# A change to a kernel

A Trainium2 kernel in Tile. Each change is traced through the code before it is run; then its result is given, and at the end why.

## The inputs

From the reference program:

~~~python
D_MODEL = 2048
BATCH = 1
SEQ = 256
DEPTH = 1
HEAD_DIM_A = 64
HQ_A = 16
HKV_A = 4
GQA_GROUP = HQ_A // HKV_A
WINDOW = 128
ROPE_THETA = 10000.0
H_B = 4
DK_B = D_MODEL // 2 // H_B
DV_B = D_MODEL // H_B
GK_RANK = 16
GK_NORMALIZER = 16.0
CHUNK = 64
D_FF = ((8 * D_MODEL // 3 + 255) // 256) * 256
CONV_WIDTH = 3
EPS = 1e-6
Q_A = HQ_A * HEAD_DIM_A
KV_A = HKV_A * HEAD_DIM_A
QK_B = H_B * DK_B
V_B = H_B * DV_B
SPLIT_SIZES = (Q_A, KV_A, KV_A, QK_B, QK_B, V_B, GK_RANK, V_B, D_MODEL, D_MODEL)
IN_COLS = sum(SPLIT_SIZES)
kernel_name = "hybrid_swa_gla_convffn_block"
_drawn_inputs = setup_inputs
def setup_inputs(seed: int = 0) -> dict:
    key = jax.random.key(seed)
    ks = jax.random.split(key, 24)
    def nrm(k, shape, scale):
        return jax.random.normal(k, shape, jnp.float32) * scale
    L, D = DEPTH, D_MODEL
    return {
        "x": nrm(ks[0], (BATCH, SEQ, D), 1.0),
        "c": nrm(ks[1], (BATCH, D), 1.0),
        "positions": jnp.broadcast_to(jnp.arange(SEQ, dtype=jnp.int32), (BATCH, SEQ)),
        "w_mod": nrm(ks[2], (L, D, 6 * D), 0.5 * D ** -0.5),
        "b_mod": nrm(ks[3], (L, 6 * D), 0.02),
        "mix_norm_pre": 1.0 + nrm(ks[4], (L, D), 0.02),
        "mix_norm_post": 1.0 + nrm(ks[5], (L, D), 0.02),
        "w_in": nrm(ks[6], (L, D, IN_COLS), D ** -0.5),
        "attn_sinks": nrm(ks[7], (L, HQ_A), 0.5),
        "w_gk_up": nrm(ks[8], (L, GK_RANK, QK_B), GK_RANK ** -0.5),
        "b_gk": nrm(ks[9], (L, QK_B), 0.1),
        "gla_norm": 1.0 + nrm(ks[10], (L, DV_B), 0.02),
        "w_branch_attn": nrm(ks[11], (L, Q_A, D), Q_A ** -0.5),
        "w_branch_gla": nrm(ks[12], (L, V_B, D), V_B ** -0.5),
        "w_out": nrm(ks[13], (L, D, D), D ** -0.5),
        "ffn_norm_pre": 1.0 + nrm(ks[14], (L, D), 0.02),
        "ffn_norm_post": 1.0 + nrm(ks[15], (L, D), 0.02),
        "w_up": nrm(ks[16], (L, D, 2 * D_FF), D ** -0.5),
        "conv_w": nrm(ks[17], (L, CONV_WIDTH, 2 * D_FF), CONV_WIDTH ** -0.5),
        "conv_b": nrm(ks[18], (L, 2 * D_FF), 0.02),
        "w_down": nrm(ks[19], (L, D_FF, D), D_FF ** -0.5),
    }
def setup_inputs(seed=0):
    import zlib
    import numpy as np
    out = dict(_drawn_inputs(seed))
    spreads = {}
    factors = {'mix_norm_pre': 5.344,
     'mix_norm_post': 8.0,
     'attn_sinks': 200.0,
     'b_gk': 4.575,
     'gla_norm': 8.0,
     'ffn_norm_pre': 20.514,
     'ffn_norm_post': 93.373,
     'conv_b': 22.205}
    for name, (base, spread) in spreads.items():
        noise = np.random.default_rng([zlib.crc32(name.encode()), seed]).standard_normal(out[name].shape)
        drawn = base * np.exp(spread * noise) if base else spread * noise
        out[name] = jnp.asarray(drawn.astype(out[name].dtype))
    for name, factor in factors.items():
        out[name] = (out[name] * factor).astype(out[name].dtype)
    return out
~~~

## The kernel

This version passes the check below. Parts that the changes do not touch are left out, as marked.

~~~python
from contextlib import ExitStack
import numpy as np
import concourse.bass as bass
import concourse.tile as tile
from concourse import mybir
from concourse._compat import with_exitstack
F32 = mybir.dt.float32
F32R = mybir.dt.float32r
I32 = mybir.dt.int32
AF = mybir.ActivationFunctionType
ALU = mybir.AluOpType
AX = mybir.AxisListType
ET = mybir.EngineType
P = 128
D = 2048
KC = D // P
TOK = 256
EPS = 1e-6
NFF = 44
NG = 22
HW = 1024
C_ID, C_INV, C_MASK, C_SCAN = 0, 128, 160, 416
C_END = 672
V_BMOD, V_PRE1, V_POST1, V_PRE2, V_POST2, V_BGK, V_SINK = 0, 96, 112, 128, 144, 160, 168
V_END = 184
W_GN, W_CW, W_CB = 0, 512, 512 + 264
W_END = 512 + 352
@with_exitstack
def block_kernel(ctx: ExitStack, tc: tile.TileContext, x, cvec, pos, idn, cst, vec, vec2, gmask,
# ... lines 30 to 32 left out
    const = ctx.enter_context(tc.tile_pool(name="const", bufs=1))
    big = ctx.enter_context(tc.tile_pool(name="big", bufs=1))
    rawp = ctx.enter_context(tc.tile_pool(name="rawp", bufs=4))
    hip = ctx.enter_context(tc.tile_pool(name="hip", bufs=3))
    lop = ctx.enter_context(tc.tile_pool(name="lop", bufs=3))
    tmp = ctx.enter_context(tc.tile_pool(name="tmp", bufs=6))
    sgp = ctx.enter_context(tc.tile_pool(name="sgp", bufs=3))
    vbp = ctx.enter_context(tc.tile_pool(name="vbp", bufs=2))
    sm = ctx.enter_context(tc.tile_pool(name="sm", bufs=4))
    psp = ctx.enter_context(tc.tile_pool(name="psp", bufs=1, space=bass.MemoryType.PSUM))
    def bank(i):
        return psp.tile([P, 512], F32, name=f"ps{i}", tag=f"b{i}")
    def region(tag, shape, name, dt=F32):
        return big.tile(shape, dt, name=name, tag=tag)
    def t2k():
        return tmp.tile([P, 512], F32, name="t2k", tag="t2k")
    def small(n, tag):
        return sm.tile([P, n], F32, name=tag, tag=tag)
    S = {}
    ident = const.tile([P, P], F32, name="ident")
    ccol = const.tile([P, KC], F32, name="ccol")
    nc.sync.dma_start(out=ccol, in_=cvec)
    nc.sync.dma_start(out=ident, in_=idn)
    xh = region("A", [P, 2, D], "xh")
    for t in range(2):
        for q in range(2):
            nc.sync.dma_start(out=xh[:, t, q * HW:(q + 1) * HW], in_=x[t][:, q * HW:(q + 1) * HW])
    vc = const.tile([P, V_END], F32, name="vc")
    posi = const.tile([P, 2], I32, name="posi")
    cs = const.tile([P, C_END - P], F32, name="cs")
    vc2 = const.tile([P, W_END], F32, name="vc2")
    gm = const.tile([P, P], I32, name="gm")
    auxb = [const.tile([P, HW], F32, name=f"aux{i}") for i in range(3)]
    sqj = auxb[2][:, 768:].bitcast(mybir.dt.bfloat16)
    def late_consts():
        nc.sync.dma_start(out=vc2[:, W_CW:], in_=vec2[:, W_CW:])
        nc.sync.dma_start(out=cs, in_=cst[:, P:])
        nc.sync.dma_start(out=gm, in_=gmask)
        nc.sync.dma_start(out=posi, in_=pos)
    def cc(o, n):
        return cs[:, o - P:o - P + n]
    onec = const.tile([P, 1], F32, name="onec")
    nc.gpsimd.memset(onec, 1.0)
    modc = const.tile([P, 96], F32, name="modc")
    acol = const.tile([P, 32], F32, name="acol")
    gcol = const.tile([P, 32], F32, name="gcol")
    mhalf = const.tile([P, 4], F32, name="mhalf")
    nc.gpsimd.memset(mhalf, -0.5)
    hx = region("H", [P, KC, 2, TOK], "h", F32R)
    h_hi, h_lo = hx[:, :, 0], hx[:, :, 1]
    def rstd_of(ss, n, denom):
        ms = small(n, f"ms{n}")
        nc.vector.tensor_scalar(out=ms, in0=ss, scalar1=1.0 / denom, scalar2=EPS, op0=ALU.mult, op1=ALU.add)
        rs = small(n, f"rs{n}")
        nc.gpsimd.tensor_tensor(rs, ms, mhalf[:, :n], op=ALU.pow)
        return rs
    def diag_of(rs):
        dg = sgp.tile([P, P], F32, name="diag", tag="diag", bufs=2)
        nc.vector.tensor_scalar(out=dg, in0=ident, scalar1=rs, scalar2=None, op0=ALU.mult)
        return dg
    cact = region("cact", [P, D], "cact")
    bf1 = region("BF", [P, 2, KC, TOK], "bf1")
    xnT = bf1[:, 0]
    junk = bf1[:, 1].rearrange("p (t c) k -> p t (c k)", t=2)
    head = ExitStack()
    head.enter_context(tc.manual_schedule(engines={ET.DVE, ET.Activation}))
    nc.scalar.activation(ccol, ccol, AF.Silu)
    nc.scalar.dma_start(out=vc, in_=vec)
    cps = []
    for n in range(4):
        ps = bank((2, 6, 3, 7)[n])
        for j in range(4):
            nc.tensor.transpose(ps[:, j * P:(j + 1) * P], ccol[:, 4 * n + j:4 * n + j + 1].to_broadcast([P, P]), ident)
        cps.append(ps)
    ssx = [small(2, "ssx") for _ in range(2)]
    def c_copy(n):
        nc.scalar.copy(cact[:, n * 512:(n + 1) * 512], cps[n])
    def square_v(t, q):
        xs = xh[:, t, q * HW:(q + 1) * HW]
        nc.vector.scalar_tensor_tensor(out=junk[:, t, q * HW:(q + 1) * HW], in0=xs, scalar=1.0, in1=xs,
                                       op0=ALU.mult, op1=ALU.mult, accum_out=ssx[t][:, q:q + 1])
    def rstd_x(t):
        ssy = small(1, "ssy")
        nc.vector.tensor_tensor(ssy, ssx[t][:, 0:1], ssx[t][:, 1:2], op=ALU.add)
        return rstd_of(ssy, 1, float(D))
    c_copy(0)
    square_v(0, 0)
    nc.scalar.activation(junk[:, 0, HW:], xh[:, 0, HW:], AF.Square, accum_out=ssx[0][:, 1:2])
    for n in range(1, 4):
        c_copy(n)
    rs = rstd_x(0)
    square_v(1, 0)
    nc.scalar.activation(junk[:, 1, HW:], xh[:, 1, HW:], AF.Square, accum_out=ssx[1][:, 1:2])
    dg0 = diag_of(rs)
    rs = rstd_x(1)
    for q in range(2):
        xs = xh[:, 1, q * HW:(q + 1) * HW]
        nc.vector.tensor_scalar(out=xs, in0=xs, scalar1=rs, scalar2=None, op0=ALU.mult)
    bw = modc[:, 16:32]
    nc.vector.scalar_tensor_tensor(out=bw, in0=vc[:, V_BMOD + 16:V_BMOD + 32], scalar=1.0,
                                   in1=vc[:, V_PRE1:V_PRE1 + 16], op0=ALU.add, op1=ALU.mult)
    def x_transposes(t, qs=range(4)):
        for q in qs:
            pt = bank((0, 4, 1, 5, 2, 6, 3, 7)[4 * t + q])
            for j in range(4):
                xc = xh[:, t, (4 * q + j) * P:(4 * q + j + 1) * P]
                if t == 0:
                    nc.tensor.matmul(out=pt[:, j * P:(j + 1) * P], lhsT=xc, rhs=dg0, start=True, stop=True)
                else:
                    nc.tensor.transpose(pt[:, j * P:(j + 1) * P], xc, ident)
            nc.scalar.copy(xnT[:, 4 * q:4 * q + 4, t * P:(t + 1) * P], pt.rearrange("p (c t) -> p c t", c=4))
    items, aux = [], []
    n_parts = [0]
    def aux_half(pos, **kw):
        aux.append(dict(pos=pos, **kw))
    def mod_halves(idx, post=None):
        it = {}
        return [dict(kind="mod", src=wM[idx], it=it, idx=idx, half=h, post=post) for h in range(2)]
    def bias_halves(c):
        return [dict(kind="bias", src=wS[c], c=c, half=h) for h in range(2)]
    def spread(halves, lo, hi):
        for i, a in enumerate(halves):
            aux_half(lo + i * (hi - lo) // len(halves), **a)
    def w_item(src, n, mm, side=1, hold=None):
        items.append(dict(kind="w", src=src, n=n, mm=mm, side=side, hold=hold))
        n_parts[0] += -(-n // HW)
    def mod_proc(a, half, raw):
        idx, it = a["idx"], a["it"]
        if half == 0:
            it["acc"] = small(2, "macc")
        acc = it["acc"]
        nc.vector.scalar_tensor_tensor(out=raw, in0=raw, scalar=1.0, in1=cact[:, half * HW:(half + 1) * HW],
                                       op0=ALU.mult, op1=ALU.mult, accum_out=acc[:, half:half + 1])
        if idx < 32:
            c = idx % 16
            w, b, o = (1.0, vc[:, V_BMOD + c:V_BMOD + c + 1], modc) if idx < 16 else (vc[:, V_PRE1 + c:V_PRE1 + c + 1], bw[:, c:c + 1], acol)
            o = o[:, c:c + 1]
            nc.scalar.activation(o, acc[:, half:half + 1], AF.Identity, scale=w, bias=o if half else b)
            if half:
                a["post"]()
            return
        if half == 0:
            return
        nc.vector.scalar_tensor_tensor(out=modc[:, idx:idx + 1], in0=acc[:, 0:1], scalar=acc[:, 1:2],
                                       in1=vc[:, V_BMOD + idx:V_BMOD + idx + 1], op0=ALU.add, op1=ALU.add)
        if a["post"]:
            a["post"]()
    def bias_proc(a, half, raw):
        c = a["c"]
        sh = modc[:, c:c + 1]
        if c == 0 and half == 0:
            S["E"] = region("E", [P, 2, D], "bias_v")
        acc = S["E"][:, 0, half * HW:(half + 1) * HW]
        if c == 0:
            nc.vector.tensor_scalar(out=acc, in0=raw, scalar1=sh, scalar2=None, op0=ALU.mult)
        else:
            nc.vector.scalar_tensor_tensor(out=acc, in0=raw, scalar=sh, in1=acc, op0=ALU.mult, op1=ALU.add)
        if c == KC - 1 and half:
            side.append(bias_side())
    def aux_load(i):
        a = aux[i]
        if i < N_EARLY:
            if i == 0:
                S["early"] = region("E", [P, 4, HW], "early")
            raw = S["early"][:, i % 4]
        else:
            raw = auxb[i % (3 if i < N_PRE else 2)]
        a["raw"], a["lq"] = raw, S.get("q", 0)
        nc.sync.dma_start(out=raw, in_=a["src"][:, a["half"] * HW:(a["half"] + 1) * HW])
    def aux_proc(i):
        a = aux[i]
        go = mod_proc if a["kind"] == "mod" else bias_proc
        if i < N_EARLY:
            return go(a, a["half"], a.pop("raw"))
        with tc.issue_after(los[max(k for k in los if k <= a["lq"] + LAG)]):
            go(a, a["half"], a.pop("raw"))
    def load(it, half):
        w = min(it["n"], HW)
        raw = rawp.tile([P, HW], F32, name="raw", tag="raw")
        it["raw", half] = raw[:, :w]
        if it.get("blk"):
            nc.sync.dma_start(out=raw.rearrange("p (f k) -> p f k", f=4), in_=it["src"][:, :, half * 256:half * 256 + 256])
        else:
            nc.sync.dma_start(out=raw[:, :w], in_=it["src"][:, half * HW:half * HW + w])
    def prep(it, half, defer=False):
        raw = it.pop(("raw", half))
        w = min(it["n"], HW)
        if it["hold"]:
            tag, new, o = it["hold"]
            if new and half == 0:
                S["held", tag] = region(tag, [P, 8 if tag == "H" else 4, HW], "held", F32R)
            hi, lo = S["held", tag][:, o + half], S["held", tag][:, o + 2 + half]
            split_to(hi, lo, raw)
        elif it["mm"] is gk_mm:
            hi, lo = hip.tile([P, HW], F32R, name="hi", tag="hi"), None
            hl = hi[:, :2 * w].rearrange("p (c s n) -> p c s n", s=2, n=16)
            split_to(hl[:, :, 0], hl[:, :, 1], raw.rearrange("p (c n) -> p c n", n=16))
        else:
            hi = hip.tile([P, HW], F32R, name="hi", tag="hi")
            lo = lop.tile([P, HW], F32R, name="lo", tag="lo")
            nc.scalar.copy(hi[:, :w], raw)
            if defer:
                it["w", half] = (hi, lo)
                return lambda: nc.vector.tensor_tensor(lo[:, :w], raw, hi[:, :w].bitcast(F32), op=ALU.subtract)
            los[it["q"] + half] = nc.vector.tensor_tensor(lo[:, :w], raw, hi[:, :w].bitcast(F32), op=ALU.subtract).ins
        it["w", half] = (hi, lo)
# ... lines 239 to 241 left out
    def side_step(n=1):
        for _ in range(n):
            while side:
                try:
                    next(side[0])
                    break
                except StopIteration:
                    side.pop(0)
    def mm3(o, lh, ll, rh, rl, start, stop):
        nc.tensor.matmul(out=o, lhsT=lh, rhs=rh, start=start, stop=False)
        nc.tensor.matmul(out=o, lhsT=lh, rhs=rl, start=False, stop=False)
        nc.tensor.matmul(out=o, lhsT=ll, rhs=rh, start=False, stop=stop)
    def split_to(hi_ap, lo_ap, src_ap):
        nc.scalar.copy(hi_ap, src_ap)
        nc.vector.tensor_tensor(lo_ap, src_ap, hi_ap.bitcast(F32), op=ALU.subtract)
    def outer_mm(c, n_all, x_of, evac, split=False, mid=None):
        def one(c, t, n, hi, lo):
            xh_, xl_ = x_of()
            i = 4 * t + n
            if c == 0:
                S["acc", i] = bank(i)
            ns = slice((n % 2) * 512, (n % 2 + 1) * 512)
            ts = slice(t * P, (t + 1) * P)
            mm3(S["acc", i], xh_(c)[:, ts], xl_(c)[:, ts], hi[:, ns], lo[:, ns], c == 0, c == n_all - 1)
            if c == n_all - 1:
                evac(t, n, S["acc", i])
        def go(it, half, hi, lo):
            if half == 0 and c == 0 and x_of is h_of and evac is evac_1:
                xh_, xl_ = x_of()
                for k in range(3):
                    for n in range(2):
                        for t in range(2):
                            if k == 0:
                                S["acc", 4 * t + n] = bank(4 * t + n)
                            nc.tensor.matmul(out=S["acc", 4 * t + n], lhsT=(xh_, xh_, xl_)[k](0)[:, t * P:(t + 1) * P],
                                             rhs=(hi, lo, hi)[k][:, n * 512:(n + 1) * 512], start=k == 0, stop=False)
                return
            if not split or c < n_all - 3:
                for n in (2 * half, 2 * half + 1):
                    for t in range(2):
                        one(c, t, n, hi, lo)
                return
            for n in (2 * half, 2 * half + 1):
                one(c, 0, n, hi, lo)
            S["held", c, half] = (hi, lo)
            if c == n_all - 1 and half == 1:
                cs_ = range(n_all - 3, n_all)
                for c_, n in [(c_, n) for c_ in cs_ for n in range(4)] if mid else [(c_, n) for n in range(4) for c_ in cs_]:
                    if n == 2 and c_ == n_all - 1 and mid:
                        mid()
                    one(c_, 1, n, *S["held", c_, n // 2])
        return go
    def half_mm(bi, half, hi, lo, x2, nk):
        if half == 0:
            S["hb"] = bank(bi)
        ps = S["hb"]
        for j in range(8):
            c = half * 8 + j
            fs = slice(j * P, (j + 1) * P)
            a = (ps, hi[:, fs], x2[:, c].rearrange("p s t -> p (s t)"))
            b = (ps[:, :TOK], lo[:, fs], x2[:, c, 0])
            for o, w, m in ((a, b) if c < nk - 1 else (b, a)):
                nc.tensor.matmul(out=o, lhsT=w, rhs=m, start=c == 0 and o is ps, stop=c == nk - 1 and o is ps)
        return ps if (half + 1) * 8 == nk else None
    def halves(o, ps, scale=1.0):
        nc.scalar.activation(o, ps[:, TOK:], AF.Copy, scale=scale)
        nc.vector.scalar_tensor_tensor(out=o, in0=ps[:, :TOK], scalar=scale, in1=o, op0=ALU.mult, op1=ALU.add)
        return o
    def make_h1(c):
        def go():
            a = acol[:, c:c + 1]
            nc.scalar.activation(h_hi[:, c], xnT[:, c], AF.Copy, scale=a)
            if c == 0:
                S["lo0"]()
            nc.vector.scalar_tensor_tensor(out=h_lo[:, c], in0=xnT[:, c], scalar=a, in1=h_hi[:, c].bitcast(F32),
                                           op0=ALU.mult, op1=ALU.subtract)
        return go
    def make_h2(c):
        def go():
            ht = t2k()[:, :TOK]
            nc.scalar.activation(ht, xnT[:, c], AF.Identity, scale=acol[:, c:c + 1], bias=modc[:, c:c + 1])
            split_to(h_hi[:, c], h_lo[:, c], ht)
        return go
    def h_of():
        return lambda c: h_hi[:, c], lambda c: h_lo[:, c]
    def evac_1(t, n, ps):
        if t == 0 and n == 0:
            S["C"] = region("C", [P, 4096], "qkv")
            S["qkv"] = S["C"][:, 0:3072].rearrange("p (t n) -> p t n", t=2)
            S["vb", 3] = vbp.tile([P, 2, 512], F32, name="vb", tag="vb")
        dst = S["vb", 3][:, t] if n == 3 else S["qkv"][:, t, n * 512:(n + 1) * 512]
        if t == 0 or n < 2:
            nc.scalar.copy(dst, ps)
        else:
            nc.vector.tensor_copy(dst, ps)
    for c in range(KC):
        spread(mod_halves(16 + c, make_h1(c)), n_parts[0], n_parts[0] + 2)
        w_item(wS[c], D, outer_mm(c, KC, h_of, evac_1), side=0)
    def evac_2(t, n, ps):
        if t == 0 and n == 0:
            S["gs"] = region("A", [P, 2, D], "gs")
        g = S["gs"][:, t, n * 512:(n + 1) * 512]
        nc.scalar.activation(g, ps, AF.Silu)
        nc.vector.tensor_tensor(g, g, vc2[:, W_GN:W_GN + 512], op=ALU.mult)
    for c in range(KC):
        spread(mod_halves(c, make_h2(c)), n_parts[0] - 2, n_parts[0])
        w_item(wOG[c], D, outer_mm(c, KC, h_of, evac_2), side=0)
        if c == 12:
            items[-1]["start"] = lambda: nc.sync.dma_start(out=vc2[:, :W_CW], in_=vec2[:, :W_CW])
        if c == 14:
            items[-1]["start"] = lambda: gk_load()
    N_EARLY = len(aux)
    cos2 = const.tile([P, 2, 64], F32, name="cos2")
    sin2 = const.tile([P, 2, 64], F32, name="sin2")
    def rope_tables():
        posf = small(2, "posf")
        nc.vector.tensor_copy(posf, posi)
        tb = t2k()
        ang, kk, r = (tb[:, i * 64:(i + 1) * 64] for i in range(3))
        for t in range(2):
            nc.vector.tensor_scalar(out=ang[:, t * 32:(t + 1) * 32], in0=cc(C_INV, 32),
                                    scalar1=posf[:, t:t + 1], scalar2=None, op0=ALU.mult)
        MAGIC = 12582912.0
        nc.vector.tensor_scalar(out=kk, in0=ang, scalar1=float(1.0 / (2 * np.pi)), scalar2=MAGIC,
                                op0=ALU.mult, op1=ALU.add)
        nc.vector.tensor_scalar(out=kk, in0=kk, scalar1=MAGIC, scalar2=None, op0=ALU.subtract)
        c3 = 2 * np.pi - 6.28125
        c3h = float(np.round(c3 * 2 ** 20) / 2 ** 20)
        c3l = float(c3 - c3h)
        src = ang
        for k_ in (6.25, 0.03125, c3h, c3l):
            nc.vector.scalar_tensor_tensor(out=r, in0=kk, scalar=-k_, in1=src, op0=ALU.mult, op1=ALU.add)
            src = r
        PI = 3.1415925
        nc.vector.tensor_scalar(out=r, in0=r, scalar1=PI, scalar2=-PI, op0=ALU.min, op1=ALU.max)
        r3 = r.rearrange("p (t d) -> p t d", t=2)
        nc.scalar.activation(sin2[:, :, 32:64], r3, AF.Sin)
        nc.vector.scalar_tensor_tensor(out=kk, in0=r, scalar=-1.0, in1=r, op0=ALU.mult, op1=ALU.min)
        nc.vector.tensor_scalar(out=kk, in0=kk, scalar1=float(np.pi / 2), scalar2=None, op0=ALU.add)
        k3 = kk.rearrange("p (t d) -> p t d", t=2)
        nc.scalar.activation(cos2[:, :, 0:32], k3, AF.Sin)
        nc.vector.tensor_copy(cos2[:, :, 32:64], cos2[:, :, 0:32])
        nc.vector.tensor_scalar(out=sin2[:, :, 0:32], in0=sin2[:, :, 32:64], scalar1=-1.0, scalar2=None,
                                op0=ALU.mult)
    def gk_mm(it, half, hi, lo):
        ps = bank(0)
        for c in range(KC):
            nc.tensor.matmul(out=ps[:32], lhsT=hi[:, c * 32:(c + 1) * 32], rhs=hx[:, c].rearrange("p s t -> p (s t)"),
                             start=c == 0, stop=c == KC - 1)
        S["bsc"] = bf1[:, 0]
        halves(S["bsc"][:32, 8], ps[:32])
    def gk_load():
        S["wks"] = []
        for hh in range(2):
            wk = t2k()
            for r in range(2):
                nc.sync.dma_start(out=wk[16 * r:16 * r + 16], in_=wgkup[hh])
            S["wks"].append(wk)
    def gk_side():
        bt, wks = S["bsc"], S["wks"]
        yield
        for hh in range(2):
            for pr in range(2):
                ps = bank(2 + 2 * hh + pr)
                for j in range(2):
                    f = pr * 2 + j
                    nc.tensor.matmul(out=ps[:, j * TOK:(j + 1) * TOK], lhsT=wks[hh][:32, f * P:(f + 1) * P],
                                     rhs=bt[:32, 8], start=True, stop=True)
                xx, nn = t2k(), t2k()
                with tc.manual_schedule(engines={ET.Activation}):
                    for j in range(2):
                        f = hh * 4 + pr * 2 + j
                        nc.scalar.activation(xx[:, j * TOK:(j + 1) * TOK], ps[:, j * TOK:(j + 1) * TOK], AF.Identity,
                                             bias=vc[:, V_BGK + f:V_BGK + f + 1])
                    if hh == 0 and pr == 0:
                        nc.scalar.preload_act_table_set("natural_log_exp_and_others")
# ... lines 418 to 422 left out
                for j in range(2):
                    nc.vector.tensor_tensor_scan(bt[:, f0 + j], cc(C_SCAN, TOK), nn[:, j * TOK:(j + 1) * TOK], 0.0,
                                                 ALU.mult, ALU.add)
                yield
    def qk_mm(f, n):
        def go(it, half, hi, lo):
            if n == 0 and half == 0:
                S["qkb"] = bf1[:, 1]
            ps = half_mm(1 - n % 2, half, hi, lo, hx, KC)
            if ps is None:
                return
            halves(S["qkb"][:, f], ps, 0.0625 if f < 8 else 1.0)
            if n % 4 == 3:
                side.append(gla_scores(n // 4))
        return go
    first_bias = n_parts[0]
    w_item(wGK, 256, gk_mm, side=0)
    items[-1]["start"] = late_consts
    for n in range(16):
# ... lines 442 to 444 left out
        if n == 0:
            items[-1]["start"] = lambda: side.append(gk_side())
        if n == 1:
            items[-1]["start"] = lambda: make_at()
        if n == 13:
            items[-1]["start"] = rope_tables
    def make_at():
        for i in range(4):
            if i < 2:
                a = S["C"][:, 3072 + 384 * i:3456 + 384 * i].rearrange("p (a b) -> p a b", a=3)
            else:
                a = const.tile([P, 3, P], F32, name=f"at{i}")
            nc.gpsimd.memset(a, 0.0)
            at_bufs.append(a)
    def gla_scores(h):
# ... lines 460 to 464 left out
        def v4(a):
            return a.rearrange("p (f n c) -> p f n c", f=2, c=64)
        def v3(a):
            return a.rearrange("p (f t) -> p f t", f=2)
# ... lines 469 to 472 left out
        for f in range(2):
            nc.vector.tensor_tensor(v4(d)[:, f], b4[:, f], b4[:, f, :, 32:33].to_broadcast([P, 4, 64]),
                                    op=ALU.subtract)
        nc.scalar.activation(e, d, AF.Exp, scale=0.0625)
        nc.vector.tensor_tensor(qm, q2, v3(e), op=ALU.mult)
        nc.scalar.activation(d, d, AF.Exp, scale=-0.0625)
        nc.vector.tensor_tensor(km, k2, v3(d), op=ALU.mult)
        yield
        eb = t2k()
        nc.scalar.activation(v3(eb), b2, AF.Exp, scale=0.0625)
        nc.vector.tensor_tensor(qi, q2, v3(eb), op=ALU.mult)
        d2 = t2k()
        for f in range(2):
            nc.vector.tensor_tensor(v4(d2)[:, f], b4[:, f, :, 63:64].to_broadcast([P, 4, 64]), b4[:, f],
                                    op=ALU.subtract)
        nc.scalar.activation(d2, d2, AF.Exp, scale=0.0625)
        nc.vector.tensor_tensor(ks, k2, v3(d2), op=ALU.mult)
        fac = small(8, "fac")
        nc.gpsimd.memset(fac, 1.0)
        fk = fac[:, 0:4].rearrange("p (f n) -> p f n", f=2)
# ... lines 493 to 504 left out
        at = at_bufs[h]
        psm = bank(6)
        psx = bank(7)
        for t in range(2):
            for f in range(2):
                nc.tensor.matmul(out=psm[:, t * P:(t + 1) * P], lhsT=km[:, f, t * P:(t + 1) * P],
                                 rhs=qm[:, f, t * P:(t + 1) * P], start=(f == 0), stop=(f == 1))
            for f in range(2):
                nc.tensor.matmul(out=psx[:64, t * 64:(t + 1) * 64], lhsT=ks[:, f, t * P:t * P + 64],
                                 rhs=qi[:, f, t * P + 64:(t + 1) * P], start=(f == 0), stop=(f == 1))
        for f in range(2):
            nc.tensor.matmul(out=psm[:, 2 * P:3 * P], lhsT=kx[:, f], rhs=qx[:, f], start=(f == 0), stop=(f == 1))
        for t in range(2):
            blk = at[:, 2 * t]
# ... lines 519 to 522 left out
    def gla_out(h):
# ... lines 524 to 526 left out
        on = []
        ss = small(2, "ssg")
        pss = []
        for t in range(2):
            ps = bank(4 + t)
            pss.append(ps)
            if t == 0:
                nc.tensor.matmul(out=ps, lhsT=at[:, 0], rhs=vb[:, 0], start=True, stop=True)
            else:
                nc.tensor.matmul(out=ps, lhsT=at[:, 1], rhs=vb[:, 0], start=True, stop=False)
                nc.tensor.matmul(out=ps, lhsT=at[:, 2], rhs=vb[:, 1], start=False, stop=True)
            o = t2k()
            nc.scalar.activation(o, ps, AF.Square, accum_out=ss[:, t:t + 1])
            on.append(o)
        rs = rstd_of(ss, 2, 512.0)
        for t in range(2):
            nc.vector.scalar_tensor_tensor(out=on[t], in0=pss[t], scalar=rs[:, t:t + 1],
# ... lines 544 to 556 left out
    def drain_outs():
        while S.get("outs", 0) < 4:
            side_step()
    def blk_mm(bi, u):
        def go(it, half, hi, lo):
# ... lines 562 to 572 left out
            if bi == 0:
                v = vbp.tile([P, 2, 512], F32, name="vb", tag="vb")
# ... lines 575 to 589 left out
    def bias_side():
        on = t2k()[:, :P]
        nc.gpsimd.memset(on, 1.0)
        onr = sgp.tile([P, P], F32R, name="ones", tag="diag", bufs=2)
        nc.scalar.copy(onr, on)
        for pair in ((3, 0), (1, 2)):
            parts = []
            for n in pair:
                hl = [tmp.tile([P, 512], F32R, name="bias_s", tag="t2k") for _ in range(2)]
# ... lines 599 to 679 left out
        def ptrans(gp, t, u, sc, par):
            nb = t + 1
            hn = 4 // nb
            ps = bank(4)
            for kb in range(nb):
                for j in range(hn):
                    nc.tensor.transpose(ps[:, (kb * hn + j) * P:(kb * hn + j + 1) * P],
                                        sc[par][:, j * nb * P + kb * P:j * nb * P + (kb + 1) * P], ident)
            pT = t2k()
            nc.scalar.copy(pT, ps)
            return pT
# ... lines 691 to 718 left out
        def go(it, half, hi, lo):
            if u == 0 and half == 0:
                S["tacc"] = [bank(i) for i in banks]
            xh_, xl_ = x_of()
            for t in range(2):
                ts = slice(t * P, (t + 1) * P)
                for kk in range(2):
                    c = u * 4 + half * 2 + kk
                    wh, wl = (w.rearrange("p (f c k) -> p f c k", f=4, c=2)[:, :, kk] for w in (hi, lo))
                    mm3(S["tacc"][t], xh_(c)[:, ts], xl_(c)[:, ts], wh, wl, c == 0, c == nk - 1)
                if c == nk - 1:
                    evac(t, S["tacc"][t])
        return go
    def blk_item(src, n, u, *a, **kw):
        w_item(src[4 * n:4 * n + 4, :, u * 512:(u + 1) * 512].rearrange("f p k -> p f k"), D, *a, **kw)
        items[-1]["blk"] = True
    def tb(n):
        if ("tb", n) not in S:
            if n < 2:
                S["tb", n] = vbp.tile([P, 2, 512], F32, name="tb", tag="vb")
            else:
                S["tb", n] = (S["C"][:, 3072:4096] if n == 2 else S["E2"][:, 2560:3584]).rearrange("p (t e) -> p t e", t=2)
        return S["tb", n]
    def gb_evac(n):
        return lambda t, ps: nc.scalar.activation(tb(n)[:, t], ps, AF.Sigmoid)
    def ob_evac(n):
        return lambda t, ps: nc.vector.tensor_tensor(tb(n)[:, t], ps, tb(n)[:, t], op=ALU.mult)
    def ga_evac(n):
        def go(t, ps):
            S["sg", t] = t2k()
            nc.scalar.activation(S["sg", t], ps, AF.Sigmoid)
        return go
    def oa_evac(n):
        def go(t, ps):
            if n == 0 and t == 0:
                mg = region("BF", [P, 2, 16, TOK], "mg", F32R)
                S["mgd"] = mg[:, 0], mg[:, 1]
            sg = S["sg", t]
            nc.vector.tensor_tensor(sg, ps, sg, op=ALU.mult)
            nc.vector.tensor_tensor(sg, sg, tb(n)[:, t], op=ALU.add)
            if t:
                side.append(mg_side(n, [S["sg", 0], S["sg", 1]]))
        return go
    def mg_side(n, sg):
        for t in range(2):
            yield
            pt = bank((3, 7)[t])
            for j in range(4):
                nc.tensor.transpose(pt[:, j * P:(j + 1) * P], sg[t][:, j * P:(j + 1) * P], ident)
            hl = [m[:, 4 * n:4 * n + 4, t * P:(t + 1) * P] for m in S["mgd"]]
            split_to(*hl, pt.rearrange("p (j t) -> p j t", t=P))
    def ob_of():
        return lambda c: S["ob"][:, c, 0], lambda c: S["ob"][:, c, 1]
    def oa_of():
        return lambda c: S["oa"][:, c, 0], lambda c: S["oa"][:, c, 1]
# ... lines 774 to 792 left out
    def bcast_row(key, cols, banks):
        on = t2k()[:, :P]
        nc.gpsimd.memset(on, 1.0)
        onr = sgp.tile([P, P], F32R, name="ones", tag="diag", bufs=2)
# ... lines 797 to 800 left out
        for n in range(4):
            if n % 2 == 0:
                S[key, n // 2] = vbp.tile([P, 1024], F32, name="row", tag="vb")
            ps = bank(banks[n % len(banks)])
            dgs = []
            for part in (0, 16):
                dg = tmp.tile([P, 512], F32R, name="dgr", tag="t2k")
# ... lines 808 to 814 left out
            nc.scalar.copy(S[key, n // 2][:, (n % 2) * 512:(n % 2 + 1) * 512], ps)
    def row(key, n):
        return S[key, n // 2][:, (n % 2) * 512:(n % 2 + 1) * 512]
    def resid_side():
        nc.vector.tensor_tensor(gcol[:, 0:16], modc[:, 32:48], vc[:, V_POST1:V_POST1 + 16], op=ALU.mult)
        yield from bcast_row("g1r", gcol[:, 0:16], (5, 6))
        yield
    def load_x():
        S["xr"] = region("E", [P, 2, D], "xr")
        for t in range(2):
            nc.sync.dma_start(out=S["xr"][:, t], in_=x[t])
    def g2_side():
        nc.vector.tensor_tensor(gcol[:, 16:32], modc[:, 80:96], vc[:, V_POST2:V_POST2 + 16], op=ALU.mult)
        yield from bcast_row("g2r", gcol[:, 16:32], (4, 5, 6, 7))
        yield
    def rstd4(ss):
        jk, ms, rs = small(4, "r4j"), small(1, "r4m"), small(1, "r4r")
        nc.vector.tensor_scalar(out=jk, in0=ss, scalar1=1.0 / D, scalar2=EPS, op0=ALU.mult, op1=ALU.add, accum_out=ms)
        nc.gpsimd.tensor_tensor(rs, ms, mhalf[:, :1], op=ALU.pow)
        return rs
# ... lines 835 to 876 left out
    def out_sums(n, ps):
        nc.scalar.activation(sqj, ps, AF.Square, accum_out=S["ss4"][:, n:n + 1])
        yg = t2k()
        nc.vector.tensor_tensor(yg, ps, row("g1r", n), op=ALU.mult)
        S["yg"].append(yg)
    def out_x1(t, rs):
        x1, xr = S["x1"][:, t], S["xr"][:, t]
        ss = S["ssx"] = small(4, "ss4")
        for n in range(4):
            ns = slice(n * 512, (n + 1) * 512)
            nc.vector.scalar_tensor_tensor(out=x1[:, ns], in0=S["yg"][n], scalar=rs, in1=xr[:, ns], op0=ALU.mult,
                                           op1=ALU.add)
            nc.scalar.activation(sqj, x1[:, ns], AF.Square, accum_out=ss[:, n:n + 1])
    def h2_first():
        nc.vector.scalar_tensor_tensor(out=acol[:, 16:32], in0=modc[:, 64:80], scalar=1.0,
                                       in1=vc[:, V_PRE2:V_PRE2 + 16], op0=ALU.add, op1=ALU.mult)
        S["h2x"] = region("H", [P, KC, 2, TOK], "h2", F32R)
        S["h2"] = S["h2x"][:, :, 0], S["h2x"][:, :, 1]
        for n in range(4):
            h2_mm(0, n)
        for n in range(2):
            h2_act(0, n)
            h2_shift(0, n)
            h2_split(0, n)
    def keep_warm():
        wm = bank(4)
        for _ in range(52):
            nc.tensor.matmul(out=wm[:, :TOK], lhsT=S["mgd"][0][:, 0, :P], rhs=S["mgd"][0][:, 0], start=True, stop=True)
    def h2_mm(t, n):
        pt = bank(4 * t + n)
        S["h2p", t, n] = pt
        for j in range(4):
            c = 4 * n + j
            nc.tensor.matmul(out=pt[:, j * P:(j + 1) * P], lhsT=S["x1"][:, t, c * P:(c + 1) * P], rhs=S["dg", t],
                             start=True, stop=True)
    def h2_act(t, n, js=range(3)):
        if js[0] == 0:
            S["h2t", t, n] = t2k()
        ht, pt = S["h2t", t, n], S["h2p", t, n]
        for j in js:
            c = 4 * n + j
            nc.scalar.activation(ht[:, j * P:(j + 1) * P], pt[:, j * P:(j + 1) * P], AF.Identity,
                                 scale=acol[:, 16 + c:17 + c], bias=modc[:, 48 + c:49 + c])
    def h2_shift(t, n):
        ht, pt = S["h2t", t, n], S["h2p", t, n]
        c = 4 * n + 3
        nc.vector.tensor_scalar(out=ht[:, 3 * P:], in0=pt[:, 3 * P:], scalar1=acol[:, 16 + c:17 + c],
                                scalar2=modc[:, 48 + c:49 + c], op0=ALU.mult, op1=ALU.add)
    def h2_split(t, n, js=range(4)):
        j0, j1 = js[0], js[-1] + 1
        cs_ = slice(4 * n + j0, 4 * n + j1)
        hh, hl = (S["h2"][i][:, cs_, t * P:(t + 1) * P] for i in range(2))
        ht = S["h2t", t, n][:, j0 * P:j1 * P].rearrange("p (j t) -> p j t", t=P)
        nc.vector.tensor_copy(hh, ht)
        nc.vector.tensor_tensor(hl, ht, hh.bitcast(F32), op=ALU.subtract)
    def mg_of():
        return lambda c: S["mgd"][0][:, c], lambda c: S["mgd"][1][:, c]
    for c in range(KC):
        w_item(wO[c], D, outer_mm(c, KC, mg_of, evac_out, True, h2_first),
# ... lines 936 to 939 left out
        if c == 11:
            spread([h for i in [*range(32, 48), *range(64, 80), *range(48, 64)] for h in mod_halves(i)], first_rest, n_parts[0])
    act = {}
    def act_hi(i):
        return act["a"][:, i] if i < 16 else act["c"][:, i - 16]
    def act_lo(i):
        return act["b"][:, i] if i < 16 else act["c"][:, 8 + i - 16]
    def up_mm(i, part, gi):
        def go(it, half, hi, lo):
# ... lines 949 to 952 left out
            ps = half_mm(2 * (gi % 2) + part, half, hi, lo, S["h2x"], KC)
            if ps is None:
                return
            if part == 0:
# ... lines 957 to 961 left out
            u = halves(auxb[2][:, j * TOK:(j + 1) * TOK], ps)
            nc.scalar.activation(z, u, AF.Identity, scale=w2, bias=vc2[:, W_CB + f:W_CB + f + 1])
            nc.vector.scalar_tensor_tensor(out=z[:, 1:], in0=u[:, 0:TOK - 1], scalar=w1, in1=z[:, 1:],
                                           op0=ALU.mult, op1=ALU.add)
            nc.vector.scalar_tensor_tensor(out=z[:, 2:], in0=u[:, 0:TOK - 2], scalar=w0, in1=z[:, 2:],
                                           op0=ALU.mult, op1=ALU.add)
            if part == 0:
                nc.scalar.activation(z, z, AF.Silu)
# ... lines 970 to 974 left out
    def evac_y1(t, n, ps):
        if t == 0 and n == 0:
            S["y1"] = region("C", [P, 2, D], "y1")
        dst = S["y1"][:, t, n * 512:(n + 1) * 512]
        if t:
            nc.vector.tensor_copy(dst, ps)
        else:
            nc.scalar.copy(dst, ps)
    def evac_y2(t, n, ps):
        if n == 0:
            S["ss4"] = small(4, "ss4")
            S["yg"] = []
        y1 = S["y1"][:, t]
        def gate(m):
            yg = t2k()
            (nc.gpsimd if m < 2 + t else nc.vector).tensor_tensor(yg, y1[:, m * 512:(m + 1) * 512], row("g2r", m),
                                                                  op=ALU.mult)
            S["yg"].append(yg)
        ns = slice(n * 512, (n + 1) * 512)
        nc.vector.tensor_tensor(y1[:, ns], ps, y1[:, ns], op=ALU.add)
        nc.scalar.activation(sqj, y1[:, ns], AF.Square, accum_out=S["ss4"][:, n:n + 1])
        gate(n)
        if n < 3:
            return
        rs = rstd4(S["ss4"])
        for n in range(4):
            ns = slice(n * 512, (n + 1) * 512)
            y = y1[:, ns]
            nc.vector.scalar_tensor_tensor(out=y, in0=S["yg"][n], scalar=rs, in1=S["x1"][:, t, ns], op0=ALU.mult,
                                           op1=ALU.add)
            nc.sync.dma_start(out=out[t * P:(t + 1) * P, ns], in_=y)
    N_PRE = len(aux)
    first_g2 = n_parts[0] + 4
    for grp in range(2):
        for gi in range(NG):
            i = grp * NG + gi
            w_item(wU[i], D, up_mm(i, 0, gi))
            if grp == 1 and gi == 2:
                items[-1]["start"] = lambda: side.append(g2_side())
            w_item(wU[NFF + i], D, up_mm(i, 1, gi))
        for gi in range(NG):
            w_item(wD[grp * NG + gi], D, outer_mm(gi, NG, lambda: (act_hi, act_lo), evac_y2 if grp else evac_y1, bool(grp)),
                   hold={NG - 3: ("H", True, 0), NG - 2: ("H", False, 4)}.get(gi) if grp else None)
        if grp == 0:
            spread([h for i in range(80, 96) for h in mod_halves(i)], first_g2, n_parts[0] - 4)
    LD, PR = 4, 3
    parts = []
    for it in items:
        nh = -(-it["n"] // HW)
        it["q"] = len(parts)
        parts += [(it, hf, hf == nh - 1) for hf in range(nh)]
    n = len(parts)
    assert n == n_parts[0]
    loaded = aux_loaded = aux_done = 0
    late = []
    S["prep_up"] = lambda: prep(*late.pop(0)[:2], defer=True)
    def aux_step(q):
        nonlocal aux_loaded, aux_done
        while aux_done < len(aux) and aux[aux_done]["pos"] <= q:
            aux_proc(aux_done)
            aux_done += 1
        while aux_loaded < min(len(aux), aux_done + (4 if aux_done < N_EARLY - 2 else 3 if aux_done < N_PRE - 2 else 2)):
            aux_load(aux_loaded)
            aux_loaded += 1
    for q in range(n + PR):
        S["q"] = q
        if q >= PR:
            it, hf, last = parts[q - PR]
            if hf == 0 and "start" in it:
                it["start"]()
            it["mm"](it, hf, *it.pop(("w", hf)))
            if it.get("wo") == 0 and hf == 0:
                side_step(2)
            if last:
                side_step(it["side"])
        if q < n:
            early = aux_done < N_EARLY
            while loaded < min(q + LD, n):
                if q == 0 and loaded % 2 == 0:
                    for _ in range(2):
                        aux_load(aux_loaded)
                        aux_loaded += 1
                load(*parts[loaded][:2])
                loaded += 1
            if early and q:
                aux_step(q)
            if q >= PR and it.get("wo") == KC - 1:
                late += parts[q:q + 2] if hf == 0 else []
            elif q == 0:
                x_transposes(0, range(3))
                S["lo0"] = prep(*parts[q][:2], defer=True)
                x_transposes(0, range(3, 4))
                x_transposes(1, range(1))
                aux_step(1)
                lo1 = prep(*parts[1][:2], defer=True)
                x_transposes(1, range(1, 4))
                lo1()
                head.close()
            elif q > 1:
                prep(*parts[q][:2])
            if not early:
                aux_step(q)
    assert aux_done == len(aux)
    assert not side
def _pack_a(w):
    k, f = w.shape
    return np.ascontiguousarray(w.reshape(k // P, P, f // P, P).transpose(2, 1, 0, 3)).reshape(f // P, P, k)
def _arrays(inp):
    g = {k: np.asarray(v) for k, v in inp.items()}
    f32 = np.float32
    w_in = g["w_in"][0]
    a = {}
    a["x"] = np.ascontiguousarray(g["x"][0].reshape(2, P, D))
    a["cvec"] = np.ascontiguousarray(g["c"].reshape(KC, P).T)
    a["pos"] = np.ascontiguousarray(g["positions"][0].reshape(2, P).T)
    cst = np.zeros((P, C_END), f32)
    cst[:, C_ID:C_ID + P] = np.eye(P, dtype=f32)
    cst[:, C_INV:C_INV + 32] = (10000.0 ** (-np.arange(0, 64, 2, dtype=np.float64) / 64)).astype(f32)
    i = np.arange(P)[:, None]
    j = np.arange(2 * P)[None]
    dist = P + i - j
    cst[:, C_MASK:C_MASK + 256] = np.where((dist >= 0) & (dist < P), 0.0, -1e30)
    cst[:, C_SCAN:C_SCAN + TOK] = (np.arange(TOK) % 64 != 0)
    a["cst"] = cst
    a["idn"] = np.ascontiguousarray(cst[:, C_ID:C_ID + P])
    def cols(v):
        return v.reshape(-1, P).T
    a["vec"] = np.ascontiguousarray(np.concatenate(
        [cols(g["b_mod"][0]), cols(g["mix_norm_pre"][0]), cols(g["mix_norm_post"][0]), cols(g["ffn_norm_pre"][0]),
         cols(g["ffn_norm_post"][0]), cols(g["b_gk"][0]), np.broadcast_to(g["attn_sinks"][0], (P, 16))], axis=1))
    a["vec2"] = np.ascontiguousarray(np.concatenate(
        [np.broadcast_to(g["gla_norm"][0], (P, 512))] + [cols(g["conv_w"][0][k]) for k in range(3)]
        + [cols(g["conv_b"][0])], axis=1))
    jj, ii = np.arange(P)[:, None], np.arange(P)[None]
    a["gmask"] = ((jj <= ii) & (jj // 64 == ii // 64)).astype(np.int32)
    a["wgkup"] = np.ascontiguousarray(g["w_gk_up"][0].reshape(16, 2, 512).transpose(1, 0, 2))
# ... lines 1111 to 1128 left out
_ORDER = ["x", "cvec", "pos", "idn", "cst", "vec", "vec2", "gmask", "wgkup", "wM", "wS", "wOG", "wGK", "wQK", "wV",
          "wGA", "wGB", "wBA", "wBB", "wO", "wU", "wD"]
def kernel(**inputs):
# ... lines 1132 to 1136 left out
    for name in _ORDER:
        v = arrs[name]
        arrays[f"in_{name}_dram"] = v
        args.append(nc.dram_tensor(f"in_{name}_dram", v.shape, mybir.dt.from_np(v.dtype), kind="ExternalInput").ap())
    o = nc.dram_tensor("out_0_dram", (TOK, D), F32, kind="ExternalOutput").ap()
# ... lines 1142 to 1146 left out
~~~

## The check

Each version is built for the chip and then run in the instruction-level simulator with its race detector on. The run must end, and the outputs must be finite and agree with the reference within bounds. A version can fail by a data race, a semaphore race, a deadlock, NaN or inf, wrong values, a read of memory that it has not written, or a refusal by the build. The simulator fills memory that was never written with NaN and refuses most reads of bytes that still belong to an earlier tile. Tile gives a tile its slot at its first write; tiles of one tag take their slots in the order in which the code first writes them, while other ready work may be reordered; a deadlock over slots is found when the kernel is built.

## Change 1, to the kernel above

~~~diff
--- before.py
+++ after.py
@@ -97,37 +97,39 @@
     head = ExitStack()
     head.enter_context(tc.manual_schedule(engines={ET.DVE, ET.Activation}))
     nc.scalar.activation(ccol, ccol, AF.Silu)
-    nc.scalar.dma_start(out=vc, in_=vec)
     cps = []
     for n in range(4):
         ps = bank((2, 6, 3, 7)[n])
         for j in range(4):
             nc.tensor.transpose(ps[:, j * P:(j + 1) * P], ccol[:, 4 * n + j:4 * n + j + 1].to_broadcast([P, P]), ident)
         cps.append(ps)
-    ssx = [small(2, "ssx") for _ in range(2)]
+    ps = bank(0)
+    for _ in range(22):
+        nc.tensor.transpose(ps[:, :P], ident, ident)
+    ssx = [small(3, "ssx") for _ in range(2)]
     def c_copy(n):
         nc.scalar.copy(cact[:, n * 512:(n + 1) * 512], cps[n])
     def square_v(t, q):
         xs = xh[:, t, q * HW:(q + 1) * HW]
         nc.vector.scalar_tensor_tensor(out=junk[:, t, q * HW:(q + 1) * HW], in0=xs, scalar=1.0, in1=xs,
                                        op0=ALU.mult, op1=ALU.mult, accum_out=ssx[t][:, q:q + 1])
-    def rstd_x(t):
-        ssy = small(1, "ssy")
-        nc.vector.tensor_tensor(ssy, ssx[t][:, 0:1], ssx[t][:, 1:2], op=ALU.add)
-        return rstd_of(ssy, 1, float(D))
     c_copy(0)
     square_v(0, 0)
     nc.scalar.activation(junk[:, 0, HW:], xh[:, 0, HW:], AF.Square, accum_out=ssx[0][:, 1:2])
     for n in range(1, 4):
         c_copy(n)
-    rs = rstd_x(0)
+    ssy = small(1, "ssy")
+    nc.vector.tensor_tensor(ssy, ssx[0][:, 0:1], ssx[0][:, 1:2], op=ALU.add)
+    dg0 = diag_of(rstd_of(ssy, 1, float(D)))
     square_v(1, 0)
-    nc.scalar.activation(junk[:, 1, HW:], xh[:, 1, HW:], AF.Square, accum_out=ssx[1][:, 1:2])
-    dg0 = diag_of(rs)
-    rs = rstd_x(1)
-    for q in range(2):
-        xs = xh[:, 1, q * HW:(q + 1) * HW]
-        nc.vector.tensor_scalar(out=xs, in0=xs, scalar1=rs, scalar2=None, op0=ALU.mult)
+    nc.scalar.activation(junk[:, 1, HW:HW + 512], xh[:, 1, HW:HW + 512], AF.Square, accum_out=ssx[1][:, 1:2])
+    xs = xh[:, 1, HW + 512:]
+    nc.vector.scalar_tensor_tensor(out=junk[:, 1, HW + 512:], in0=xs, scalar=1.0, in1=xs, op0=ALU.mult, op1=ALU.mult,
+                                   accum_out=ssx[1][:, 2:3])
+    ssy = small(1, "ssy")
+    nc.vector.scalar_tensor_tensor(out=ssy, in0=ssx[1][:, 0:1], scalar=ssx[1][:, 2:3], in1=ssx[1][:, 1:2],
+                                   op0=ALU.add, op1=ALU.add)
+    rs1 = rstd_of(ssy, 1, float(D))
     bw = modc[:, 16:32]
     nc.vector.scalar_tensor_tensor(out=bw, in0=vc[:, V_BMOD + 16:V_BMOD + 32], scalar=1.0,
                                    in1=vc[:, V_PRE1:V_PRE1 + 16], op0=ALU.add, op1=ALU.mult)
@@ -141,6 +143,10 @@
                 else:
                     nc.tensor.transpose(pt[:, j * P:(j + 1) * P], xc, ident)
             nc.scalar.copy(xnT[:, 4 * q:4 * q + 4, t * P:(t + 1) * P], pt.rearrange("p (c t) -> p c t", c=4))
+    def x_scale():
+        nc.scalar.activation(xh[:, 1, :HW], xh[:, 1, :HW], AF.Copy, scale=rs1)
+        aux_step(0)
+        nc.vector.tensor_scalar(out=xh[:, 1, HW:], in0=xh[:, 1, HW:], scalar1=rs1, scalar2=None, op0=ALU.mult)
     items, aux = [], []
     n_parts = [0]
     def aux_half(pos, **kw):
@@ -330,7 +336,7 @@
             S["qkv"] = S["C"][:, 0:3072].rearrange("p (t n) -> p t n", t=2)
             S["vb", 3] = vbp.tile([P, 2, 512], F32, name="vb", tag="vb")
         dst = S["vb", 3][:, t] if n == 3 else S["qkv"][:, t, n * 512:(n + 1) * 512]
-        if t == 0 or n < 2:
+        if t == 0 or n < 1:
             nc.scalar.copy(dst, ps)
         else:
             nc.vector.tensor_copy(dst, ps)
@@ -344,12 +350,16 @@
         nc.scalar.activation(g, ps, AF.Silu)
         nc.vector.tensor_tensor(g, g, vc2[:, W_GN:W_GN + 512], op=ALU.mult)
     for c in range(KC):
-        spread(mod_halves(c, make_h2(c)), n_parts[0] - 2, n_parts[0])
+        if c:
+            spread(mod_halves(c, make_h2(c)), n_parts[0] - 1, n_parts[0] + 1)
+        else:
+            spread(mod_halves(c, make_h2(c)), 24, 30)
         w_item(wOG[c], D, outer_mm(c, KC, h_of, evac_2), side=0)
         if c == 12:
             items[-1]["start"] = lambda: nc.sync.dma_start(out=vc2[:, :W_CW], in_=vec2[:, :W_CW])
         if c == 14:
             items[-1]["start"] = lambda: gk_load()
+    aux.sort(key=lambda a: a["pos"])
     N_EARLY = len(aux)
     cos2 = const.tile([P, 2, 64], F32, name="cos2")
     sin2 = const.tile([P, 2, 64], F32, name="sin2")
@@ -1054,6 +1064,8 @@
                     for _ in range(2):
                         aux_load(aux_loaded)
                         aux_loaded += 1
+                    if loaded == 0:
+                        nc.sync.dma_start(out=vc, in_=vec)
                 load(*parts[loaded][:2])
                 loaded += 1
             if early and q:
@@ -1061,13 +1073,16 @@
             if q >= PR and it.get("wo") == KC - 1:
                 late += parts[q:q + 2] if hf == 0 else []
             elif q == 0:
-                x_transposes(0, range(3))
+                x_transposes(0, range(2))
+                x_scale()
+                x_transposes(0, range(2, 3))
                 S["lo0"] = prep(*parts[q][:2], defer=True)
                 x_transposes(0, range(3, 4))
                 x_transposes(1, range(1))
                 aux_step(1)
+                x_transposes(1, range(1, 3))
                 lo1 = prep(*parts[1][:2], defer=True)
-                x_transposes(1, range(1, 4))
+                x_transposes(1, range(3, 4))
                 lo1()
                 head.close()
             elif q > 1:
~~~

### Trace

1. Hunks in order.
 - Head: the `nc.scalar.dma_start(out=vc, in_=vec)` line goes.
 - 22 transposes of `ident` into `bank(0)` are added.
 - `ssx` becomes [P, 3]; `rstd_x` is inlined; the second half of the token-tile 1 square is split between ACT (512) and DVE (512). The scaling of `xh[:, 1]` leaves the head.
 - `x_scale` is new: ACT scales `xh[:, 1, :HW]`, `aux_step(0)` runs, DVE scales the rest.
 - `evac_1`: `n < 2` becomes `n < 1`.
 - The second mod loop gets new positions, and `aux.sort` by `pos` follows.
 - Main loop, q == 0: `nc.sync.dma_start(out=vc, in_=vec)` is added under `if loaded == 0`.
 - The q == 0 order of `x_transposes`, `x_scale` and `prep` changes.

2. Removed DMA of `vc`: who reads `vc` now, and in what order with the write? The tile is `vc = const.tile([P, V_END], F32, name="vc")`, with no write at that line. The old write stood right after the Silu on `ccol`. The new write stands in `for q in range(n + PR)`, in the `while loaded < min(q + LD, n)` loop, at q = 0, loaded = 0, after two `aux_load` calls. Readers found: `mod_proc` (`vc[:, V_BMOD + c...]`, `vc[:, V_PRE1 + c...]`), the `bw` line, `gk_side`, `resid_side`, `g2_side`, `h2_first`. The `mod_proc` calls begin in `aux_step(0)` inside `x_scale`, which runs after the load loop of q = 0, so they follow the write. The other side generators run later still. The `bw` line is held for step 3.

3. The `bw` line is untouched context in the diff: `nc.vector.scalar_tensor_tensor(out=bw, in0=vc[:, V_BMOD + 16:V_BMOD + 32], scalar=1.0, in1=vc[:, V_PRE1:V_PRE1 + 16], ...)`. It is not inside a function; it executes while the head is traced, just after `rs1 = rstd_of(ssy, 1, float(D))` and before `def x_transposes`. The main loop, with the only DMA into `vc`, is hundreds of lines later. Could another printed line write `vc` earlier? `late_consts` writes `vc2`, `cs`, `gm`, `posi`; no line but the moved one has `out=vc`. Lines 30 to 32 lie above the creation of `vc` and cannot write it.

4. Could dependence tracking or scheduling put the DMA first? Dependences come from the access history in traced order: when `bw` is traced, `vc` has no writer, so no RAW edge exists. The later DMA gets at most a WAR edge behind the `bw` read, which fixes the wrong order. `manual_schedule` over DVE and Activation, judging by its name, would keep DVE in code order; it gives no edge from a later DMA. The input `vec` is therefore not in SBUF when the 32 columns are read. The read is of bytes that no instruction has written, on every schedule. The NaN fill would go through `bw` into `acol` by `bias = b` at half 0 and then into all of `h`, so the read is not harmless.

5. Warm-up transposes: output `ps[:, :P]` in bank 0, in and identity `ident`, loaded by the second sync DMA. The tile is never read; the next owner is `x_transposes(0, range(2))` at bank 0, another TensorE write, and MATMULs complete in order by the Trainium skill's TensorE page. Banks 2, 6, 3, 7 of `cps` are separate tiles. Closes.

6. Sums: `ssx[0]` columns 0 and 1 are written and read; column 2 is neither. `ssx[1]` column 0 comes from `square_v(1, 0)` (elements 0 to 1023), column 1 from ACT (1024 to 1535), column 2 from DVE (1536 to 2047); together 2048, all three read once. `ssy` is two tiles of a tag with four slots. Those squares precede the in-place scaling, whose write is ordered behind them. Closes.

7. `x_scale`: `aux_step` is a closure name defined before the call at run time. At q = 0 the load loop loads aux 0 and 1 at loaded 0, aux 2 and 3 at loaded 2. `aux_step(0)` processes pos 0 (idx 16, half 0), then loads aux 4 into `early` slot 0, whose read was just traced. `aux_step(1)` processes idx 16, half 1, and runs `make_h1(0)`: it needs `xnT[:, 0]` for both token tiles, written by q = 0 transposes of t = 0 and `x_transposes(1, range(1))`, and `S["lo0"]`, set before. `lop` first writes stay lo0, then lo1. Scaled `xh[:, 1]` precedes the transposes of t = 1. Closes.

8. Positions: the first loop gives 0 to 31. The second gives 24 and 27 for idx 0, then 31 + 2c and 32 + 2c: 33, 34 for c = 1, 61, 62 for c = 15. A stable sort keeps half 0 ahead of half 1. Around 24 to 27 the live `macc` tiles are idx 28, idx 0, idx 29: three of four slots. `make_h2(0)` at q = 27 rewrites `h` chunk 0, whose first-pass matmuls were traced at q = 3 and 4; the read for `wOG[0]` is at q = 35. For c = 15: written at q = 62, read at q = 65, against first-pass reads at q = 33 and 34. Closes.

9. `evac_1` moves one copy (t = 1, n = 1) to VectorE: PSUM fp32 to SBUF, legal. Closes in that line.

10. Weighing: one fault stands, certain on every schedule and met in the head: `bw` reads `vc` before its first write. NaN reaching later values is its consequence and comes after it; a refusal when the tile without a slot is read is possible but rests on unseen builder behaviour. The forecast is a read of unwritten memory.

Verdict before the run: it reads memory that it has not written, or goes out of bounds (chance of passing: 3 in 100).

### Result

The version read memory that it had not written, or went out of bounds.

~~~text
RuntimeError: Attempt to read data for sbuf tensor vc_96 (id: 9) accessed memory that's uninitialized
~~~

## Trying a fix

Steps 3 and 4 found this fault: `vc_96` in the message is the tile `vc`, and the read is the `bw` line of the head. Moving that line into `x_scale` supplies a written `vc` and keeps the DMA where the change put it.

~~~diff
--- before.py
+++ after.py
@@ -132,6 +132,4 @@
     rs1 = rstd_of(ssy, 1, float(D))
     bw = modc[:, 16:32]
-    nc.vector.scalar_tensor_tensor(out=bw, in0=vc[:, V_BMOD + 16:V_BMOD + 32], scalar=1.0,
-                                   in1=vc[:, V_PRE1:V_PRE1 + 16], op0=ALU.add, op1=ALU.mult)
     def x_transposes(t, qs=range(4)):
         for q in qs:
@@ -146,4 +144,6 @@
     def x_scale():
         nc.scalar.activation(xh[:, 1, :HW], xh[:, 1, :HW], AF.Copy, scale=rs1)
+        nc.vector.scalar_tensor_tensor(out=bw, in0=vc[:, V_BMOD + 16:V_BMOD + 32], scalar=1.0,
+                                       in1=vc[:, V_PRE1:V_PRE1 + 16], op0=ALU.add, op1=ALU.mult)
         aux_step(0)
         nc.vector.tensor_scalar(out=xh[:, 1, HW:], in0=xh[:, 1, HW:], scalar1=rs1, scalar2=None, op0=ALU.mult)
~~~

`x_scale` runs after the load loop of q = 0 has traced the `vc` DMA, so `bw` gains a true dependence on it. `aux_step(0)`, the first user of `bw`, follows. No tile or slot is added. The manual order makes VectorE wait for `vc` there, but that DMA waits for nothing VectorE does later, so no cycle arises. What remains is a second fault that the early refusal hid, in the reordered head or the new positions. Chance of passing: 88 in 100.

The patched version passed the check.

The pass confirms that `bw` after the `vc` load, ahead of `aux_step(0)`, is enough; the patched version was not run on a chip. The patch cures the fault and keeps the rest of the change. It gives up the early `bw`: if `manual_schedule` keeps code order, as its name suggests, the scaling of `xh[:, 1, HW:]` on VectorE now also waits for `vc`. By the code, issuing `bw` right after the DMA in the load loop would do too (not run).

## Why change 1 failed

The rule is that Tile draws its edges from the access history in code order. A read with no earlier writer waits for no load, and a load traced later can only be ordered behind it. In the kernel before change 1, the scalar-queue DMA stood ahead of `bw` and gave the read its edge.

A chip would meet the fault too: by the code, `bw` would be computed from whatever SBUF held, and it feeds `acol`, the scale of `h` (not run).

The trace in hindsight. The forecast was right. Steps 3 and 4 decided it, and they hold.

Recounted: 1024 + 512 + 512 = 2048 for the `ssx[1]` columns; positions 24 and 27 for idx 0, 33 and 34 for c = 1, 61 and 62 for c = 15; `wOG[0]` is first used at q = 35 and `wOG[15]` at q = 65.

The result settles step 10's doubt: it was a read of unwritten bytes, not a refusal by the build. Step 4 judged `manual_schedule` by its name, a guess on which the fault does not depend. Steps 5 to 9 found no second fault; the patched version keeps the lines they examined and only moves the `bw` instruction into `x_scale`, and it passed.

To carry over. When a load is moved later in a Tile kernel, list every read of its destination in code order, including unchanged lines executed while the head is traced, and check that each one that needs the loaded data still comes after the moved write.
